# A change to a kernel

A Trainium2 kernel in raw Bass. Each change is traced through the code before it is run; then its result is given, and at the end why.

## The inputs

From the reference program:

~~~python
D_MODEL = 1024
BATCH = 1
SEQ = 1024
DEPTH = 2
DEC_BATCH = 8
DEC_SEQ = 8
PAST_LEN = 1024
PAGE_SIZE = 128
HEAD_DIM = 64
N_EVEN = (DEPTH + 1) // 2
N_ODD = DEPTH // 2
NSA_HEADS = 8
NSA_KV = 2
NSA_REP = NSA_HEADS // NSA_KV
CMP_STRIDE = 16
CMP_BLOCK = 2 * CMP_STRIDE
CMP_HIDDEN = 2 * HEAD_DIM
SEL_BLOCK = 64
N_SELECT = 16
WINDOW = 512
Q_BLOCK = 128
ROPE_DIM = HEAD_DIM // 4
ROPE_THETA = 500000.0
RWKV_HEADS = 8
RWKV_WIDTH = RWKV_HEADS * HEAD_DIM
LORA_W = 64
LORA_A = 64
LORA_G = 128
RWKV_GN_EPS = 64e-5
GLA_HEADS = 4
GLA_DK = D_MODEL // 2 // GLA_HEADS
GLA_DV = D_MODEL // GLA_HEADS
GLA_RANK = 16
GLA_TAU = 16.0
GLA_CHUNK = 64
D_FF = ((8 * D_MODEL // 3 + 255) // 256) * 256
NSA_Q = NSA_HEADS * HEAD_DIM
NSA_KVW = 3 * 2 * NSA_KV * HEAD_DIM
NSA_IN = NSA_Q + NSA_KVW + 3 * NSA_HEADS
RWKV_IN = 3 * RWKV_WIDTH + LORA_W + LORA_A + LORA_G
EVEN_IN = NSA_IN + RWKV_IN
MIX_WIDTH = NSA_Q + RWKV_WIDTH
GLA_KW = GLA_HEADS * GLA_DK
GLA_VW = GLA_HEADS * GLA_DV
~~~

The reference program's inputs, by name, type and shape:

~~~text
x_prompt: float32 [1, 1024, 1024]
x_sample: float32 [8, 8, 1024]
cache_nsa_kv: float32 [1, 80, 128, 4, 2, 64]
cache_nsa_win: float32 [1, 8, 512, 2, 2, 64]
state_rwkv: float32 [1, 8, 8, 64, 64]
state_rwkv_shift: float32 [1, 8, 1792]
state_gla: float32 [1, 8, 4, 128, 256]
page_table: int32 [8, 8]
norm_mix: float32 [2, 1024]
norm_ffn: float32 [2, 1024]
w_in_even: float32 [1, 1024, 3096]
nsa_qnorm: float32 [1, 64]
nsa_knorm: float32 [1, 3, 64]
cmp_w1: float32 [1, 2, 32, 64, 128]
cmp_w2: float32 [1, 2, 128, 64]
cmp_pe: float32 [1, 2, 32, 64]
rwkv_mu: float32 [1, 1792]
rwkv_w0: float32 [1, 512]
rwkv_wB: float32 [1, 64, 512]
rwkv_a0: float32 [1, 512]
rwkv_aB: float32 [1, 64, 512]
rwkv_gB: float32 [1, 128, 512]
rwkv_kk: float32 [1, 512]
rwkv_ka: float32 [1, 512]
rwkv_rk: float32 [1, 8, 64]
rwkv_ln_w: float32 [1, 512]
rwkv_ln_b: float32 [1, 512]
w_out_even: float32 [1, 1024, 1024]
w_in_odd: float32 [1, 1024, 3088]
gla_gate_up: float32 [1, 16, 512]
gla_gate_b: float32 [1, 512]
gla_norm: float32 [1, 256]
w_out_odd: float32 [1, 1024, 1024]
ffn_gate: float32 [2, 1024, 2816]
ffn_up: float32 [2, 1024, 2816]
ffn_down: float32 [2, 2816, 1024]
~~~

## The kernel

This version passes the check below. Parts that the changes do not touch are left out, as marked.

~~~python
from contextlib import ExitStack
import numpy as np
import concourse.bass as bass
from concourse import mybir
F32 = mybir.dt.float32
F32R = mybir.dt.float32r
I32 = mybir.dt.int32
BF16 = mybir.dt.bfloat16
ALU = mybir.AluOpType
ACT = mybir.ActivationFunctionType
AX = mybir.AxisListType.X
ds = bass.ds
P = 128
# ... lines 14 to 19 left out
HD = 64
# ... lines 21 to 25 left out
NSEL = 17
# ... lines 27 to 33 left out
def _constants():
# ... lines 35 to 37 left out
    parts = {
        "ident": np.eye(P),
# ... lines 40 to 61 left out
    half = 8
    inv = (np.float32(500000.0) ** (-np.arange(half, dtype=np.float32) / np.float32(half))).astype(np.float32)
# ... lines 64 to 68 left out
GLA_CONST = ("ident", "ones", "upto", "upto8", "bcol", "brow", "scan")
# ... lines 70 to 78 left out
        self.sem = ctx.enter_context(nc.semaphore(name))
# ... lines 80 to 82 left out
    def next(self, engine, n=1):
# ... lines 84 to 89 left out
    sb = lambda name, shape: ctx.enter_context(nc.sbuf_tensor(name, shape, F32))
    sem = lambda n: ctx.enter_context(nc.semaphore(n))
# ... lines 92 to 111 left out
    g.ps = ctx.enter_context(nc.psum_tensor("ps", [P, 8, 512], F32))
    return g
def allocate_mixer(g, ctx, shapes):
    sb = lambda name, shape: ctx.enter_context(g.nc.sbuf_tensor(name, shape, F32))
# ... lines 116 to 133 left out
def load_inputs(g, d):
    nc = g.nc
    with nc.Block() as block:
        @block.sync
        def _(sp):
            for c, (o, n) in enumerate(CH):
# ... lines 140 to 145 left out
def products(pe, g, bank, hi, lo, k, xh, xl, first, last):
    passes = ((hi, xh), (lo, xh), (hi, xl))
    for i, (w, x) in enumerate(passes):
        for c, (o, n) in enumerate(CH):
# ... lines 150 to 152 left out
def output_and_feed_forward(g, layer, act_in, waiting, held, w_out, gain, w_gate, w_up, w_down, const_size, resid_to, win_to, win_from):
# ... lines 154 to 158 left out
    with ExitStack() as ctx:
        sb = lambda n, shape, dt=F32, on=ctx: on.enter_context(nc.sbuf_tensor(name + n, shape, dt))
# ... lines 161 to 217 left out
        def _(pool):
# ... lines 219 to 233 left out
            def add_squares(t):
                norm.squared.next(pool)
                if t >= 1:
                    pool.drain()
                    pool.tensor_tensor(sqsum, sqsum, sq, ALU.add).then_inc(norm.summed.sem, 1)
            def add_next(t):
                norm.next_squared.next(pool)
                if t >= 1:
                    pool.drain()
                    norm.next_summed.mark(pool.tensor_tensor(g.next_sum[:, :], g.next_sum[:, :], g.next_square[:, :], ALU.add))
# ... lines 244 to 251 left out
            for part, (f0, nf) in enumerate(PARTS):
# ... lines 253 to 285 left out
        def _(pe):
# ... lines 287 to 325 left out
            for part, (f0, nf) in enumerate(PARTS):
# ... lines 327 to 350 left out
        def _(act):
# ... lines 352 to 371 left out
            def root(c):
                o, n = CH[c]
                act.wait_ge(norm.mean_ready.sem, 3 * g.norms + c + 1)
                act.activation(rs[:, o:o + n], g.ps[:, 6 + c % 2, 0:n], ACT.Sqrt, bias=g.col["eps"]).then_inc(norm.root_ready.sem, 1)
# ... lines 376 to 410 left out
            for part, (f0, nf) in enumerate(PARTS):
# ... lines 412 to 438 left out
        def _(dve):
# ... lines 440 to 449 left out
            for t in range(KT):
                dve.wait_ge(so.done, T0 + t + 1)
                for c, (o, n) in enumerate(CH):
                    m = dve.tensor_tensor(g.resid[:, t, o:o + n], g.resid[:, t, o:o + n], g.ps[:, 3 * (t % 2) + c, 0:n], ALU.add)
# ... lines 454 to 457 left out
            for c, (o, n) in enumerate(CH):
# ... lines 459 to 461 left out
            for part, (f0, nf) in enumerate(PARTS):
                n0 = D0 + part * KT
                with dve.Fori(0, nf) as i:
                    f = i + F0 + f0
                    dve.wait_ge(s.gate_done, f + 1)
                    for c, (o, n) in enumerate(CH):
# ... lines 468 to 473 left out
                    for c, (o, n) in enumerate(CH):
# ... lines 475 to 482 left out
                with dve.Fori(0, KT // 2) as i:
                    for t in range(2):
                        dve.wait_ge(s.down_done, 2 * i + n0 + t + 1)
                        for c, (o, n) in enumerate(CH):
                            r = flat(g.resid[:, ds(2 * i + t, 1), o:o + n])
                            m = dve.tensor_tensor(r, r, g.ps[:, 3 * t + c, 0:n], ALU.add)
                        m.then_inc(s.down_out, 1)
def nsa_project(g, d, rw, c):
# ... lines 491 to 494 left out
    rw_banks = [(g.ps[:, 3 + c, 0:n], o, n) for c, (o, n) in enumerate(CH)]
    tiles = [(t, min(P, TOK - t * P)) for t in range(9)]
    H = QK // HD
    with ExitStack() as ctx:
        sem = lambda s: ctx.enter_context(nc.semaphore("np_" + s))
        sb = lambda s, shape: ctx.enter_context(nc.sbuf_tensor("np_" + s, shape, F32))
# ... lines 501 to 511 left out
        normed, turned, moved, stored = sem("normed"), sem("turned"), sem("moved"), [sem("stored0"), sem("stored1")]
# ... lines 513 to 544 left out
        def _(pe):
            def project(t, R):
# ... lines 547 to 552 left out
                for k in range(KT):
# ... lines 554 to 566 left out
                    for j, (o, n) in enumerate(((0, 512), (512, 384), (QK, 408))):
                        mm = pe.matmul(g.ps[0:R, b + j, 0:n], x, w[:, k, o:o + n], start=(k == 0), stop=(k == KT - 1))
                mm.then_inc(product, 1)
            def turn(t, R):
# ... lines 571 to 573 left out
                for j in range(7):
                    mm = pe.transpose(g.ps[:, 6 + j // 4, (j % 4) * P:(j % 4) * P + R], qk[t % 2][0:R, j * P:j * P + P],
                                      g.ident[0:R, 0:R])
                mm.then_inc(turned, 1)
# ... lines 578 to 586 left out
        def _(act):
            def move(t, R):
                act.wait_ge(turned, t + 1)
# ... lines 590 to 592 left out
            for p, o, n in rw_banks:
                a = act.activation(rw_rt[:, o:o + n], p, ACT.Sqrt, bias=g.col["gneps"], scale=1.0 / HD)
            a.then_inc(rw_root, 1)
            for t, R in tiles:
# ... lines 597 to 607 left out
                act.activation(rn[0:R, 0, :], rn[0:R, 1, :], ACT.Sqrt, bias=g.col["eps"][0:R, :], scale=1.0 / HD).then_inc(root, 1)
# ... lines 609 to 615 left out
        def _(dve):
            def move(t, R):
                dve.wait_ge(turned, t + 1)
# ... lines 619 to 621 left out
            for p, o, n in rw_banks:
                dve.scalar_tensor_tensor(rw_y[:, o:o + n], p, -1.0 / HD, rw_y[:, o:o + n], ALU.mult, ALU.add)
# ... lines 624 to 630 left out
            dve.tensor_scalar(rw_y, rw_y, rw_col("lnw"), rw_col("lnb"), ALU.mult, ALU.add)
            dve.drain()
            dve.tensor_tensor(rw_y, rw_y, rw.bonus[1], ALU.add)
# ... lines 634 to 638 left out
            for t, R in tiles:
# ... lines 640 to 645 left out
                dve.tensor_reduce(rn[0:R, 1, :], sq[0:R, :].rearrange("p (h c) -> p h c", c=HD), AX, ALU.add).then_inc(summed, 1)
                if t == 0:
                    dve.wait_ge(gain_here, 16)
                if t >= 2:
                    dve.wait_ge(turned, t - 1)
# ... lines 651 to 656 left out
                dve.tensor_tensor(v, v, rn[0:R, 0, :].unsqueeze(2).to_broadcast([R, H, HD]), ALU.mult).then_inc(scaled, 1)
                dve.drain()
                cos = g.rope[0:R, t, 0:8].unsqueeze(1).to_broadcast([R, H, 8])
                sin = g.rope[0:R, t, 8:16].unsqueeze(1).to_broadcast([R, H, 8])
# ... lines 661 to 666 left out
                dve.tensor_tensor(v[:, :, 8:16], rot[0:R, 2], rot[0:R, 3], ALU.add).then_inc(normed, 1)
# ... lines 668 to 673 left out
    sem = lambda s: ctx.enter_context(nc.semaphore("nc_" + s))
# ... lines 675 to 692 left out
def nsa_compress(g, d, c):
    nc = g.nc
    with ExitStack() as ctx:
        sem = lambda s: ctx.enter_context(nc.semaphore("nc_" + s))
        sb = lambda s, shape: ctx.enter_context(nc.sbuf_tensor("nc_" + s, shape, F32))
# ... lines 698 to 704 left out
        bias = sb("bias", [P, 2])
        hid = sb("hid", [P, 2, NB + 2, NCMP])
        w_here, past_here, past_packed = c.w_here, c.past_here, c.past_packed
        rows_here, turned, moved, bias_ready = sem("rows_here"), sem("turned"), sem("moved"), sem("bias_ready")
# ... lines 709 to 724 left out
        def _(pe):
# ... lines 726 to 733 left out
            def hidden(s):
# ... lines 735 to 743 left out
                if s == 0:
                    pe.wait_ge(rows_here, 16 * 16)
                    for x in range(4):
                        for i in range(4):
                            mm = pe.transpose(g.ps[:, 4 + x, i * P:(i + 1) * P], rows[:, i, x, :], g.ident)
                        mm.then_inc(turned, 1)
# ... lines 750 to 767 left out
            spare_products(pe, g.ps[:, 5, 0:256], g.ident, g.const[:, 0:256], 8)
# ... lines 769 to 776 left out
        def _(act):
# ... lines 778 to 784 left out
            for s in range(4):
                act.wait_ge(h_done, s + 1)
                if s % 2 == 0:
                    act.activation(bias[:, s // 2:s // 2 + 1], g.ps[:, 1, 2 * NCMP:2 * NCMP + 1], ACT.Copy).then_inc(bias_ready, 1)
# ... lines 789 to 793 left out
                a = act.activation(h[:, 0:504], g.ps[:, b, 0:504], ACT.Gelu_apprx_tanh, bias=bias[:, s // 2:s // 2 + 1])
                if s % 2 == 0:
                    a = act.activation(h[:, 504:630], g.ps[:, b + 1, 0:126], ACT.Gelu_apprx_tanh, bias=bias[:, s // 2:s // 2 + 1])
                a.then_inc(h_out, 1)
        @block.vector
        def _(dve):
# ... lines 800 to 816 left out
            for s in range(4):
                dve.wait_ge(turned, s + 1)
                dve.tensor_copy(pairs[:, s + s // 2, :, :], g.ps[:, 4 + s, :].rearrange("p (n l) -> p l n", l=8)).then_inc(moved, 1)
            pack(1)
            for s in range(4):
# ... lines 822 to 824 left out
                half = slice(4 * (s % 2), 4 * (s % 2) + 4)
                if s < 2:
                    m = dve.tensor_copy(g.kcT[:, half, :], g.ps[:, 6, 0:252].rearrange("p (a n) -> p a n", n=NCMP))
                    if s == 0:
                        m = dve.tensor_copy(g.kcT[:, 8, :], g.ps[:, 7, 0:NCMP])
                else:
                    m = dve.tensor_copy(g.vc[0:NCMP, half, :, :], g.ps[0:NCMP, 4, :].rearrange("p (a x n) -> p a x n", x=2, n=HD))
# ... lines 832 to 836 left out
    sb = lambda s, shape, dt=F32: ctx.enter_context(nc.sbuf_tensor("ns_" + s, shape, dt))
# ... lines 838 to 857 left out
def nsa_prompt(g, d):
# ... lines 859 to 863 left out
        t, r, part = pairs[y]
        return len(keys(t, part)) + part
    steps = [(y, a, min(4, 2 * size(y) - a)) for y in range(len(pairs)) for a in range(0, 2 * size(y), 4)]
    of_pair = [[x for x, s in enumerate(steps) if s[0] == y] for y in range(len(pairs))]
    with ExitStack() as ctx:
        sem = lambda s: ctx.enter_context(nc.semaphore("na_" + s))
        sb = lambda s, shape, dt=F32: ctx.enter_context(nc.sbuf_tensor("na_" + s, shape, dt))
        idle = g.resid[:, :, :].rearrange("p a n -> p (a n)")
        prob = [idle[:, 0:2048].rearrange("p (a n) -> p a n", n=1024), idle[:, 2048:3584].rearrange("p (a n) -> p a n", n=768)]
        probT = [idle[:, 3584:5632].rearrange("p (s n) -> p s n", n=P), idle[:, 5632:7168].rearrange("p (s n) -> p s n", n=P)]
        top = sb("top", [P, 4, 2])
# ... lines 875 to 878 left out
        scored, maxed, expd, scaled = sem("scored"), sem("maxed"), sem("expd"), sem("scaled")
        turned, moved = sem("turned"), sem("moved")
        masks_ready, blank, summed, stored = sem("masks_ready"), sem("blank"), sem("summed"), sem("stored")
        block = ctx.enter_context(nc.Block())
        ident, causal, window = (masks[:, x, :] for x in range(3))
# ... lines 884 to 902 left out
        def _(pool):
            for x in range(2):
                pool.memset(prob[1][:, x, 640 + NCMP:768], 0.0).then_inc(blank, 1)
        @block.tensor
        def _(pe):
            def scores(y):
                t, r, part = pairs[y]
                if y >= 1:
                    pe.wait_ge(expd, 2 * y)
# ... lines 912 to 923 left out
                for a in range(0, n, 512):
                    inside = [j for j in over if a <= j * P < a + min(512, n - a)]
                    for j in inside:
                        for gr in range(2):
                            mm = pe.matmul(g.ps[:, 2 * gr + a // 512, j * P - a:j * P - a + P], ident, over[j], start=False, stop=(j == inside[-1]))
                if part == 1:
# ... lines 930 to 932 left out
                    for gr in range(2):
                        mm = pe.matmul(out[gr], ident, cmpmask[:, t, :], start=False, stop=True, skip_group_check=True)
                mm.then_inc(scored, 1)
            def turn(x):
# ... lines 937 to 942 left out
                for j in range(a, a + n):
                    gr, s = divmod(j, m)
                    at = 640 if part == 1 and s == m - 1 else s * P
                    mm = pe.transpose(g.ps[:, 4 + x % 2, (j - a) * P:(j - a) * P + P], prob[part][:, gr, at:at + P], g.ident)
                mm.then_inc(turned, 1)
            def values(y):
# ... lines 949 to 953 left out
                for s in range(n):
                    for gr in range(2):
# ... lines 956 to 959 left out
                        mm = pe.matmul(g.ps[64 * gr:64 * gr + 64, 6 + t % 2, r * P:r * P + P], v, probT[part][:, gr * n + s, :],
# ... lines 961 to 976 left out
        def _(act):
            def exponent(y, gr):
# ... lines 979 to 983 left out
                if y >= 2:
                    act.wait_ge(turned, of_pair[y - 2][-1] + 1)
                x = prob[part][:, gr, :]
                s = g.ps[:, b:b + 2, :].rearrange("p a n -> p (a n)")[:, 0:n]
                a = act.activation(x[:, 0:n], s, ACT.Exp, bias=top[:, i % 4, 0:1], accum_out=total[:, i % 4, 0:1])
                if part == 1:
                    a = act.activation(x[:, 640:640 + NCMP], g.ps[:, b + 1, 256:256 + NCMP], ACT.Exp, bias=top[:, i % 4, 1:2],
                                       accum_out=total[:, i % 4, 1:2])
                a.then_inc(expd, 1)
            def move(x):
                y, a, n = steps[x]
                part = pairs[y][2]
                act.wait_ge(turned, x + 1)
                if y >= 2:
                    act.wait_ge(summed, y - 1)
                act.activation(probT[part][:, a:a + n, :], g.ps[:, 4 + x % 2, 0:n * P].rearrange("p (a b) -> p a b", b=P), ACT.Copy)\
# ... lines 1000 to 1013 left out
        def _(dve):
            def maxima(y, gr):
# ... lines 1016 to 1020 left out
                if y >= 2:
                    dve.wait_ge(expd, i - 3)
                s = g.ps[:, b:b + 2, :].rearrange("p a n -> p (a n)")[:, 0:n]
                m = dve.tensor_reduce(top[:, i % 4, 0:1], s, AX, ALU.max, negate=True)
                if part == 1:
                    m = dve.tensor_reduce(top[:, i % 4, 1:2], g.ps[:, b + 1, 256:256 + NCMP], AX, ALU.max, negate=True)
                m.then_inc(maxed, 1)
            def weights(y, gr):
                t, r, part = pairs[y]
                i = 2 * y + gr
                dve.wait_ge(expd, i + 1)
# ... lines 1032 to 1035 left out
                x = prob[part][:, gr, :]
# ... lines 1037 to 1048 left out
            dve.tensor_copy(ident, g.ident)
# ... lines 1050 to 1066 left out
def nsa_sample(g, d):
    nc = g.nc
    with ExitStack() as ctx:
        sem = lambda s: ctx.enter_context(nc.semaphore("ns_" + s))
        sb = lambda s, shape: ctx.enter_context(nc.sbuf_tensor("ns_" + s, shape, F32))
        past, win = ([cached_rows(g, b)[x] for b in range(NB)] for x in range(2))
        past_here = g.past_here
        newv, gate = g.newv, g.gate
        qs = sb("qs", [P, NB, 32])
        prob = sb("prob", [P, 1536 + 80])
        probT = sb("probT", [P, 16, P])
        top = sb("top", [P, 3])
        total = sb("total", [P, 3])
        weight = sb("weight", [P, 3])
        imp = sb("imp", [P, 4, NSEL])
        least = sb("least", [P, 2])
# ... lines 1083 to 1094 stand in the diff
        def _(sp):
            load_past(g, d, sp, 4)
            sp.wait_ge(queries, 1)
            load_past(g, d, sp, 5)
            sp.dma_start(g.resid[:, :, :], d.x).then_inc(g.tokens_moved, 16)
            sp.wait_ge(summed, 1)
            for b in (6, 7):
                load_past(g, d, sp, b)
            sp.wait_ge(g.tokens_moved, 16)
        @block.tensor
        def _(pe):
            def combos(i):
                for j in range(4):
                    b, gr = 2 * i + j // 2, j % 2
# ... lines 1109 to 1111 left out
            def scores(i):
# ... lines 1113 to 1122 left out
                    mm = pe.matmul(g.ps[rows, 2, :].rearrange("p (a n) -> p a n", n=P), q, win[b][f, :, 0:P], start=True, stop=True)
                mm.then_inc(win_scored, 1)
                for half in range(2):
                    for rows, f, b, q in four(i):
                        mm = pe.matmul(g.ps[rows, half, :].rearrange("p (a n) -> p a n", n=P), q, past[b][f, 4 * half:4 * half + 4, 0:P],
                                       start=True, stop=True)
                    mm.then_inc(past_scored, 1)
            def turn_compressed(i):
                pe.wait_ge(cmp_norm, i + 1)
                pe.transpose(g.ps[0:NCMP, 3, 256:256 + P], prob[:, 1536 + 16:1536 + 16 + NCMP], g.ident).then_inc(cmp_turned, 1)
            def importance(i):
                pe.wait_ge(cmp_moved, i + 1)
                pe.matmul(g.ps[:, 3, 128:128 + NSEL], probT[0:NCMP, 14 + i % 2, :], g.selmap[0:NCMP, :], start=True, stop=True,
                          skip_group_check=True).then_inc(imp_row, 1)
# ... lines 1137 to 1151 stand in the diff
                for a in range(8):
                    for rows, f, b, q in four(i):
                        pe.matmul(g.ps[rows, 4, 0:64], probT[:, a, rows], past[b][:, a, P + f.start:P + f.stop], start=(a == 0), stop=False)
                for rows, f, b, q in four(i):
                    pe.matmul(g.ps[rows, 4, 0:64], probT[0:8, 12, rows], newv[:, b, f], start=False, stop=True)
            def values_rest(i):
                for a in range(4):
                    for rows, f, b, q in four(i):
                        pe.matmul(g.ps[rows, 5, 0:64], probT[:, 8 + a, rows], win[b][:, a, P + f.start:P + f.stop], start=(a == 0), stop=False)
                for rows, f, b, q in four(i):
                    pe.matmul(g.ps[rows, 5, 0:64], probT[0:8, 13, rows], newv[:, b, P + f.start:P + f.stop], start=False, stop=True)
                for rows, f, b, q in four(i):
                    mm = pe.matmul(g.ps[rows, 6, 0:64], probT[0:NCMP, 14 + i % 2, rows], g.vc[0:NCMP, b, f.start // 64, :], start=True, stop=True)
                mm.then_inc(summed, 1)
            def turn_output(i):
# ... lines 1167 to 1169 left out
                pe.transpose(g.ps[0:64, 7, 256:256 + P], o[:, :], g.ident).then_inc(o_turned, 1)
# ... lines 1171 to 1175 left out
                if i >= 1:
                    turn_output(i - 1)
                turn(i)
                if i + 1 < 4:
                    scores(i + 1)
                    turn_compressed(i + 1)
                    importance(i + 1)
                values_past(i)
                values_rest(i)
            turn_output(3)
        @block.scalar
        def _(act):
            for i in range(4):
# ... lines 1189 to 1200 stand in the diff
                            g.qT[:, :, NP:TOK].rearrange("p r (b q) -> p b r q", q=8)).then_inc(queries, 1)
            def largest(i):
                dve.wait_ge(small_scored, i + 1)
                dve.tensor_reduce(top[:, 2:3], g.ps[:, 3, 16:16 + NCMP], AX, ALU.max)
                dve.tensor_tensor(g.ps[:, 3, 0:8], g.ps[:, 3, 0:8], g.smask, ALU.add)
                dve.tensor_tensor(g.ps[:, 3, 8:16], g.ps[:, 3, 8:16], g.smask, ALU.add)
                dve.drain()
                dve.tensor_scalar(top[:, 2:3], top[:, 2:3], -1.0, None, ALU.mult)
                dve.tensor_reduce(part[:, 1:3], g.ps[:, 3, 0:16].rearrange("p (a n) -> p a n", n=8), AX, ALU.max).then_inc(cmp_maxed, 1)
                dve.wait_ge(win_scored, i + 1)
                dve.tensor_tensor(g.ps[:, 2, 0:8], g.ps[:, 2, 0:8], g.swmask, ALU.add)
                dve.wait_ge(cmp_exp, i + 1)
                dve.reciprocal(weight[:, 2:3], total[:, 2:3])
                dve.drain()
                c = prob[:, 1552:1552 + NCMP]
                dve.tensor_scalar(c, c, weight[:, 2:3], None, ALU.mult).then_inc(cmp_norm, 1)
                dve.tensor_reduce(part[:, 0:1], g.ps[:, 2, :], AX, ALU.max)
                dve.drain()
                dve.tensor_tensor(top[:, 1:2], part[:, 0:1], part[:, 2:3], ALU.max)
# ... lines 1220 to 1226 stand in the diff
                dve.wait_ge(cmp_turned, i + 1)
                dve.tensor_copy(probT[0:NCMP, 14 + i % 2, :], g.ps[0:NCMP, 3, 256:256 + P]).then_inc(cmp_moved, 1)
                dve.wait_ge(imp_row, i + 1)
                dve.tensor_copy(imp[:, 0, :], g.ps[:, 3, 128:128 + NSEL]).then_inc(imp_moved, 1)
                dve.wait_ge(imp_sum, i + 1)
                dve.tensor_copy(imp[:, 1, :], g.ps[:, 3, 192:192 + NSEL])
                dve.drain()
                dve.tensor_reduce(least[:, 0:1], imp[:, 1, 1:15], AX, ALU.min)
                dve.drain()
                dve.scalar_tensor_tensor(imp[:, 2, 1:15], imp[:, 1, 1:15], least[:, 0:1], g.blkid[:, 1:15], ALU.is_equal, ALU.mult)
                dve.drain()
                dve.tensor_reduce(least[:, 1:2], imp[:, 2, 1:15], AX, ALU.max)
                dve.drain()
                dve.tensor_scalar(imp[:, 3, 0:16], g.blkid[:, 0:16], least[:, 1:2], NEG, ALU.is_equal, ALU.mult)
                dve.drain()
                dve.tensor_tensor(blocks[:, :], blocks[:, :], imp[:, 3, 0:16], ALU.add)
                dve.drain()
                dve.tensor_reduce(part[:, 0:1], blocks[:, :], AX, ALU.max)
                dve.drain()
# ... lines 1246 to 1261 stand in the diff
            def mix(i):
                dve.wait_ge(summed, i + 1)
                dve.drain()
                dve.tensor_scalar(o[:, :], g.ps[:, 4, 0:64], weight[:, 0:1], None, ALU.mult)
                dve.drain()
                dve.scalar_tensor_tensor(o[:, :], g.ps[:, 5, 0:64], weight[:, 1:2], o[:, :], ALU.mult, ALU.add)
                dve.drain()
                dve.scalar_tensor_tensor(o[:, :], g.ps[:, 6, 0:64], gate[:, i, 0:1], o[:, :], ALU.mult, ALU.add).then_inc(mixed, 1)
            def put(i):
                dve.wait_ge(o_turned, i + 1)
                for gr in range(2):
                    for r in range(4):
                        h = 4 * gr + r
# ... lines 1275 to 1292 left out
    sb = lambda name, shape: ctx.enter_context(g.nc.sbuf_tensor(name, shape, F32))
# ... lines 1294 to 1301 left out
def rwkv_mix(g, d, late):
    nc = g.nc
    with ExitStack() as ctx:
        sb = lambda s, shape: ctx.enter_context(nc.sbuf_tensor("rw_" + s, shape, F32))
# ... lines 1306 to 1339 left out
        small, st_here, stored, y_stored = (ctx.enter_context(nc.semaphore("rw_" + n)) for n in ("small", "st_here", "stored", "y_stored"))
# ... lines 1341 to 1347 left out
def rwkv_mixed(dve, g, b, i, x, out):
# ... lines 1349 to 1352 left out
    dve.tensor_tensor(o8[:, :, 0:1], b.shift[:, i, :].unsqueeze(2), x8[:, :, 0:1], ALU.subtract)
    dve.tensor_copy(b.last[:, i, 0:8].unsqueeze(2), x8[:, :, 7:8])
    dve.tensor_copy(b.last[:, i, 8:9], x[:, NP - 1:NP])
RWKV_FIRST = [0, 3, 2, 1, 4]
def rwkv_features(g, d, b, s, w_here, small, st_here, sq, rs):
# ... lines 1358 to 1360 left out
    tiles = list(enumerate(RWKV_FIRST))
    LORA, KEYS, RECEPTANCE, GATE, VALUES = range(5)
    col = lambda name: g.col[name][:, 0:1]
    ps3 = lambda half: [(g.ps[:, 3 * half + c, 0:n], o, n) for c, (o, n) in enumerate(CH)]
    scratch, bonus_in = b.bt[1], b.kt[1]
    with nc.Block() as block:
# ... lines 1367 to 1378 left out
        def _(pe):
            def project(x, half):
                pe.wait_ge(w_here[x % 2], 16 * (x // 2 + 1))
                for k in range(KT):
                    for p, o, n in ps3(half):
                        mm = pe.matmul(p, b.w[x % 2][:, k, :], g.act[:, k, o:o + n], start=(k == 0), stop=(k == KT - 1))
                s.product.mark(mm)
            for c, (o, n) in enumerate(CH):
# ... lines 1387 to 1390 left out
            for c, (o, n) in enumerate(CH):
# ... lines 1392 to 1427 left out
        def _(act):
            def raw(x, half):
# ... lines 1430 to 1432 left out
                for p, o, n in ps3(half):
# ... lines 1434 to 1442 left out
            for c, (o, n) in enumerate(CH):
                act.wait_ge(norm.mean_ready.sem, c + 1)
                act.activation(rs[:, c, 0:n], g.ps[:, 6 + c % 2, 0:n], ACT.Sqrt, bias=g.col["eps"]).then_inc(norm.root_ready.sem, 1)
# ... lines 1446 to 1455 left out
            for p, o, n in ps3(0):
                a = act.activation(b.lw_[:, o:o + n], p, ACT.Sigmoid, bias=col("w0"))
            s.log_ready.mark(a)
            s.za_ready.next(act)
            for p, o, n in ps3(1):
                a = act.activation(b.a[:, o:o + n], p, ACT.Sigmoid, bias=col("a0"))
            s.a_ready.mark(a)
            s.decay_read.next(act)
            s.decay.mark(act.activation(b.e[:, :], b.e[:, :], ACT.Exp))
            raw(GATE, 0)
            s.decay_read.next(act)
            s.decay.mark(act.activation(b.e[:, :], b.cum[:, :], ACT.Exp, scale=-1.0))
            s.decay_read.next(act)
            s.decay.mark(act.activation(b.e[:, :], b.cum[:, :], ACT.Exp))
# ... lines 1470 to 1473 left out
        def _(dve):
            ar = lambda which: b.ar[0][:, :, which, :]
            chunked = lambda x: x.rearrange("p (c t) -> p c t", t=64)
            def mixed(x):
# ... lines 1478 to 1484 left out
                s.mixed_in.mark(dve.scalar_tensor_tensor(out, out, g.col["mu"][:, i:i + 1], y, ALU.mult, ALU.add))
            dve.wait_ge(g.param_here, 16)
            for c, (o, n) in enumerate(CH):
# ... lines 1488 to 1513 left out
            dve.tensor_tensor_scan(b.cum[:, :], g.scan, b.lw_[:, :], 0.0, ALU.mult, ALU.add)
# ... lines 1515 to 1519 left out
            dve.scalar_tensor_tensor(b.k[:, :], scratch, 1.0, b.k[:, :], ALU.add, ALU.mult)
# ... lines 1521 to 1532 left out
            dve.tensor_copy(b.endp[0][:, 0:16].unsqueeze(2), chunked(b.e[:, 0:NP])[:, :, 63:64])
            dve.tensor_copy(b.endp[0][:, 16:24].unsqueeze(2), b.e[:, NP:TOK].rearrange("p (b q) -> p b q", q=SS)[:, :, 7:8])
# ... lines 1535 to 1539 left out
def rwkv_heads(g, d, b, s, w_here, st_here, stored, y_stored, filled, taken):
# ... lines 1541 to 1562 left out
    bank = lambda j, name: BANK[place[j, name][0]]
# ... lines 1564 to 1585 left out
    with nc.Block() as block:
# ... lines 1587 to 1616 left out
        def _(pe):
            def scores(j, i):
# ... lines 1619 to 1622 left out
                for c in range(n):
                    t = slice(64 * (c0 + c), 64 * (c0 + c) + 64)
                    art = ar[:, c0 + c, :, :].rearrange("p a t -> p (a t)")
                    for x, left in enumerate((bt, kt)):
# ... lines 1627 to 1631 left out
                for q in reversed(range(0, n, 2)):
                    m = min(2, n - q)
                    t = slice(64 * (c0 + q), 64 * (c0 + q + m))
                    if m == 2:
                        both = ar[:, c0 + q:c0 + q + 2, :, :].rearrange("p c a t -> p (c a t)")[:, 64:192]
                        pe.transpose(g.ps[:, 3 + q, 0:P], both, g.ident)
                    pe.transpose(g.ps[0:64, 3 + q, 0:P], ar[:, c0 + q, 0, :], g.ident)
                    for x, src in enumerate((bt, kt, v)):
                        mm = pe.transpose(g.ps[0:64 * m, 3 + q, P * x + P:P * x + 2 * P], src[:, t], g.ident)
# ... lines 1641 to 1772 left out
            def idle(n):
                if issued[1]:
                    pe.wait_ge(taken[1], issued[1])
                spare_products(pe, g.ps[:, BANK[1], 384:512], g.ident, g.ident, n)
# ... lines 1777 to 1903 left out
        def _(act):
            def tokens(j, i):
                n = size(i)
                s.scored.next(act)
                for q in reversed(range(0, n, 2)):
                    turned = g.ps[:, 3 + q, :].rearrange("p (x h t) -> p h x t", x=4, h=2)
                    for p in range(min(2, n - q)):
                        for h in range(2):
                            a = act.activation(b.tok[ring(j, i)][halves[h], q + p, :, :], turned[halves[p], h, :, :], ACT.Copy)
# ... lines 1913 to 1927 left out
            def sigmoid(j, name, of):
# ... lines 1929 to 1932 left out
                a = act.activation((b.lw_ if z else b.a)[:, o:o + m], g.ps[:, bank(j, name), 0:m], ACT.Sigmoid, bias=g.col["w0" if z else "a0"][:, of:of + 1])
# ... lines 1934 to 1937 left out
            def decay(j, x):
                if x == 0:
                    summed.next(act)
                    a = act.activation(b.lw_[:, :], b.lw_[:, :], ACT.Exp)
                if x == 1:
                    a = act.activation(b.kt[j % 2], b.cum[:, :], ACT.Exp, scale=-1.0)
                if x == 2:
                    act.drain()
                    a = act.activation(b.cum[:, :], b.cum[:, :], ACT.Exp)
                decayed.mark(a)
            def beside(j, x):
                q = j - 1
                if 10 <= x <= 12 and j >= 1:
# ... lines 1951 to 1953 left out
                    took(j, f"var{c}", act.activation(b.bt[q % 2][:, o:o + m], g.ps[:, bank(j, f"var{c}"), 0:m], ACT.Sqrt,
                                                      bias=g.col["gneps"], scale=1.0 / HD))
                if x == 17 and j >= 1:
                    scaled.next(act)
                    shifted.mark(act.activation(b.y[q % 2], b.y[q % 2], ACT.Identity, bias=g.col["lnb"][:, q:q + 1], scale=g.col["lnw"][:, q:q + 1]))
# ... lines 1959 to 2031 left out
        def _(dve):
            def masks(j, i):
                n = size(i)
                above, upto, below = (g.above8, g.upto8, g.below8) if i == 4 else (g.above, g.upto, g.below)
                over = lambda m: m.unsqueeze(1).to_broadcast([P, n, 64])
# ... lines 2037 to 2042 left out
                dve.tensor_tensor(b.lowi[:, 0:n, :], b.low[:, 0:n, :], over(g.id2), ALU.add)
# ... lines 2044 to 2046 left out
            def inverse(j, i, level):
# ... lines 2048 to 2052 left out
                if level < 6:
                    s.powers.next(dve)
                    if level < last:
                        dve.tensor_copy(by_parity(up_[:, :, :, :].rearrange("p c x t -> p c (x t)"), n), upper_of(n))
                        s.lowered.next(dve)
                        m = dve.tensor_tensor(b.lowi[:, 0:n, :], b.low[:, 0:n, :], g.id2.unsqueeze(1).to_broadcast([P, n, 64]), ALU.add)
# ... lines 2059 to 2064 left out
                if i == 4:
                    dve.drain()
                    eight = lambda x: x.unsqueeze(1).to_broadcast([P, NB, 64])
                    rows = g.brow.unsqueeze(2).to_broadcast([P, NB, 64])
# ... lines 2069 to 2078 left out
            def update(j, i, c):
# ... lines 2080 to 2082 left out
                if i == 4:
                    s.m8_s.mark(dve.tensor_tensor(b.m8[:, 1, :, :], b.ar[j % 2][:, 16, 1, :].unsqueeze(1).to_broadcast([P, NB, 64]), g.bcol, ALU.mult))
                    s.y_ready.next(dve)
                    m = dve.tensor_tensor(b.st8[:, :, :], g.ps[:, BANK[0], :].rearrange("p (q t) -> p q t", t=64),
                                          endp[:, 16:24].unsqueeze(2).to_broadcast([P, NB, 64]), ALU.mult)
                else:
                    s.y_ready.next(dve)
                    dve.drain()
                    m = dve.scalar_tensor_tensor(b.st[j % 2][:, :], g.ps[:, 7, 64:P], endp[:, c0 + c:c0 + c + 1], b.kept[:, :], ALU.mult, ALU.add)
                s.s_out.mark(m)
                dve.drain()
            def mix(j, what, step):
# ... lines 2095 to 2103 left out
                if step == 2:
                    dve.drain()
                    mixed.mark(dve.scalar_tensor_tensor(out, out, g.col["mu"][:, tile:tile + 1], x, ALU.mult, ALU.add))
# ... lines 2107 to 2110 left out
            def beside(j, x):
# ... lines 2112 to 2114 left out
                if j >= 1:
                    y, bt = b.y[q % 2], b.bt[q % 2]
                    if 3 <= x <= 5:
                        t, ps = from_bank(j, f"mean{x - 3}")
                        took(j, f"mean{x - 3}", dve.scalar_tensor_tensor(y[:, t], ps, -1.0 / HD, y[:, t], ALU.mult, ALU.add))
# ... lines 2120 to 2134 left out
                    if x == 19:
                        shifted.next(dve)
                        dve.tensor_tensor(y, y, b.bonus[q % 2], ALU.add)
# ... lines 2138 to 2143 left out
                if j == 0:
                    if x == 7:
                        logged.next(dve)
                        dve.tensor_tensor_scan(b.cum[:, :], g.scan, b.lw_[:, :], 0.0, ALU.mult, ALU.add)
# ... lines 2148 to 2152 left out
                if x == 15:
                    squared.next(dve)
                    spared.next(dve)
                    dve.scalar_tensor_tensor(b.k[:, :], b.spare[(j + 1) % 2], 1.0, b.k[:, :], ALU.add, ALU.mult)
# ... lines 2157 to 2179 left out
                if x == 28:
                    decayed.next(dve)
                    dve.tensor_tensor(ar[:, :, 1, :], chunked(b.r[:, :]), chunked(b.cum[:, :]), ALU.mult)
                    dve.tensor_copy(endp[:, 0:16].unsqueeze(2), chunked(b.cum[:, 0:NP])[:, :, 63:64])
                    factored.mark(dve.tensor_copy(endp[:, 16:24].unsqueeze(2), b.cum[:, NP:TOK].rearrange("p (b q) -> p b q", q=SS)[:, :, 7:8]))
# ... lines 2185 to 2193 left out
                if j < 2:
                    if x == 34:
                        logged.next(dve)
                        dve.tensor_tensor_scan(b.cum[:, :], g.scan, b.lw_[:, :], 0.0, ALU.mult, ALU.add)
# ... lines 2198 to 2234 left out
        sb = lambda s, shape, dt=F32: ctx.enter_context(nc.sbuf_tensor("gl_" + s, shape, dt))
        two = lambda s, shape: [sb(f"{s}{i}", shape) for i in range(2)]
        sem = lambda s: ctx.enter_context(nc.semaphore("gl_" + s))
# ... lines 2238 to 2262 left out
def gla_heads(g, d, b, s, signal, here, first_here, small, st_here, st_stored, st8_stored, o_stored, rs):
# ... lines 2264 to 2339 left out
    with nc.Block() as block:
# ... lines 2341 to 2374 left out
        def _(pool):
# ... lines 2376 to 2388 left out
            for h in phases:
                n = h + 1
                for x in sequence(h):
                    if x == "F8":
# ... lines 2393 to 2395 left out
                        qe8_ready.mark(pool.tensor_tensor(b.qe8[:, :, :], b.qe[n % 2][:, NP:TOK].unsqueeze(1).to_broadcast([P, NB, NS]), g.bcol, ALU.mult))
# ... lines 2397 to 2399 left out
                        kt8_ready.mark(pool.tensor_tensor(b.kt8, b.kt[0:NS, 8, :].unsqueeze(1).to_broadcast([NS, NB, P]),
                                                          g.brow[0:NS, :].unsqueeze(2).to_broadcast([NS, NB, P]), ALU.mult))
# ... lines 2402 to 2404 left out
        def _(pe):
# ... lines 2406 to 2409 left out
            def dense(h, x, u, c, out, opening=False):
# ... lines 2411 to 2414 left out
                for k in range(KT):
                    if opening:
                        norm.normed.next(pe)
                    for i, (w, act) in enumerate(((wh, xh), (wl, xh), (wh, xl))):
                        mm = pe.matmul(out[:, 0:n], w[:, k, :], act[:, k, o:o + n], start=(k == 0 and i == 0), stop=(k == KT - 1 and i == 2))
                done(mm)
            def values(h, x, t, out):
# ... lines 2422 to 2427 left out
                for k in range(KT):
                    for j, (act, w) in enumerate(((xh, wh), (xh, wl), (xl, wh))):
# ... lines 2430 to 2432 left out
            def products_out(h, t):
# ... lines 2434 to 2437 left out
                if t < 8:
# ... lines 2439 to 2441 left out
                    for c, hr in enumerate(two):
# ... lines 2443 to 2480 left out
            for c, (o, n) in enumerate(CH):
# ... lines 2482 to 2484 left out
            for h in phases:
                n, q = h + 1, h - 1
                for x in sequence(h):
# ... lines 2488 to 2492 left out
                    if kind == "N":
# ... lines 2494 to 2496 left out
                        if t < 4:
                            for r in range(4):
                                mm = pe.transpose(out[:, r * P:r * P + P], raw[:, 4 * (t % 2) + r, P * (t // 2):P * (t // 2) + P], g.ident)
                        else:
                            for y in range(2):
                                mm = pe.transpose(out[:, NS * y:NS * y + NS], raw[0:NS, 8, P * y:P * y + P], g.ident[0:NS, 0:NS])
# ... lines 2503 to 2519 left out
                    if kind == "F":
# ... lines 2521 to 2529 left out
                        done(pe.transpose(out[0:R, P:2 * P], b.kd[:, t * P:t * P + R], g.ident))
        @block.scalar
        def _(act):
            def took(a):
                a.then_inc(s.taken_a, 1)
            def out(h, t):
# ... lines 2536 to 2539 left out
                act.activation(b.junk[0:R, :], ps, ACT.Square, accum_out=b.square[0:R, t:t + 1])
                o_out.mark(act.activation(b.raw[h % 2][0:R, t, :], ps, ACT.Copy))
            def roots(q):
# ... lines 2543 to 2545 left out
                act.activation(b.root[:, 0:8], b.square[:, 0:8], ACT.Sqrt, bias=g.col["eps"], scale=1.0 / 256)
                rooted.mark(act.activation(b.root[0:NS, 8:9], b.square[0:NS, 8:9], ACT.Sqrt, bias=g.col["eps"][0:NS, :], scale=1.0 / 256))
            for c, (o, n) in enumerate(CH):
                act.wait_ge(norm.mean_ready.sem, 3 * g.norms + c + 1)
                act.activation(rs[:, c, 0:n], g.ps[:, c, 0:n], ACT.Sqrt, bias=g.col["eps"]).then_inc(norm.root_ready.sem, 1)
# ... lines 2551 to 2570 left out
            for h in phases:
                n, q = h + 1, h - 1
                for x in sequence(h):
# ... lines 2574 to 2587 left out
                    if x == "L2":
# ... lines 2589 to 2591 left out
                        act.activation(b.e[:, :], b.e[:, :], ACT.Exp, scale=-1.0)
                        act.drain()
                        soft.mark(act.activation(b.e[:, :], b.e[:, :], ACT.Ln, bias=g.ones[:, 0:1]))
# ... lines 2595 to 2600 left out
                    if x == "Q2":
                        shifted.next(act)
                        act.activation(b.qe[n % 2][:, :], b.cum[:, :], ACT.Exp)
                        act.activation(b.dec[n % 2][:, :], b.ref[:, 1, :], ACT.Exp)
                        for y in (b.qs, b.ks, b.kd):
                            a = act.activation(y, y, ACT.Exp)
# ... lines 2607 to 2624 left out
        def _(dve):
            def took(m):
                m.then_inc(s.taken_d, 1)
            def step(h, t):
                dec = b.dec[h % 2]
                if t == 8:
                    o_ready.next(dve, 2)
                    dve.tensor_tensor(b.st8[:, :, :], b.st8[:, :, :], dec[:, 16:24].unsqueeze(2).to_broadcast([P, NB, 256]), ALU.mult)
# ... lines 2633 to 2636 left out
                if t < 8:
                    for c in range(2):
# ... lines 2639 to 2644 left out
                        state.mark(dve.scalar_tensor_tensor(b.st[:, (n + 1 + h) % 4, :], b.st[:, (n + h) % 4, :], dec[:, n:n + 1],
                                                            g.ps[:, c, 0:256], ALU.mult, ALU.add))
                if t >= 8:
                    y = b.st8[:, 4 * (t - 8):4 * (t - 8) + 4, :].rearrange("p (a q) t -> p a (q t)", q=2)
                    c = outer_bank(h, t)
                    state.mark(dve.tensor_tensor(y, y, g.ps[:, c:c + 2, :], ALU.add))
            def scale(q):
# ... lines 2652 to 2656 left out
                for y in range(2):
                    part = raw[:, 4 * y:4 * y + 4, :]
                    scaled.mark(dve.tensor_tensor(part, part, b.root[:, 4 * y:4 * y + 4].unsqueeze(2).to_broadcast([P, 4, 256]), ALU.mult))
# ... lines 2660 to 2675 left out
            def logs(n):
# ... lines 2677 to 2684 left out
                dve.tensor_tensor_scan(b.cum[:, :], g.scan, b.kd[:, :], 0.0, ALU.mult, ALU.add)
# ... lines 2686 to 2864 left out
~~~

## The check

Each version is built for the chip and then run in the instruction-level simulator with its race detector on. The run must end, and the outputs must be finite and agree with the reference within bounds. A version can fail by a data race, a semaphore race, a deadlock, NaN or inf, wrong values, a read of memory that it has not written, or a refusal by the build. The simulator fills memory that was never written with NaN and refuses most reads of bytes that still belong to an earlier tile.

## Change 1, to the kernel above

~~~diff
--- before.py
+++ after.py
@@ -1083,12 +1083,14 @@
         o = sb("o", [P, HD])
         oT = sb("oT", [HD, P])
         part = sb("part", [P, 7])
+        halved = sb("halved", [P, 1])
         blocks = sb("blocks", [P, 16])
         queries = sem("queries")
         small_scored, win_scored, past_scored = sem("small_scored"), sem("win_scored"), sem("past_scored")
         cmp_maxed, cmp_exp, cmp_norm, cmp_turned, cmp_moved = (sem(s) for s in
             ("cmp_maxed", "cmp_exp", "cmp_norm", "cmp_turned", "cmp_moved"))
         imp_row, imp_moved, imp_sum, dropped, expd = (sem(s) for s in ("imp_row", "imp_moved", "imp_sum", "dropped", "expd"))
+        win_maxed, past_expd = sem("win_maxed"), sem("past_expd")
         turned, moved, summed, mixed, o_turned, o_out = (sem(s) for s in ("turned", "moved", "summed", "mixed", "o_turned", "o_out"))
         block = ctx.enter_context(nc.Block())
         @block.sync
@@ -1137,15 +1139,18 @@
                 pe.wait_ge(imp_moved, i + 1)
                 pe.matmul(g.ps[:, 3, 192:192 + NSEL], g.samerow, imp[:, 0, :], start=True, stop=True, skip_group_check=True).then_inc(imp_sum, 1)
             def turn(i):
+                for x in (2, 0, 1):
+                    if x == 2:
+                        pe.wait_ge(past_expd, 2 * i + 1)
+                    if x == 1:
+                        pe.wait_ge(past_expd, 2 * i + 2)
+                    for a in range(4 * x, 4 * x + 4):
+                        mm = pe.transpose(g.ps[:, 4 + x, (a % 4) * P:(a % 4) * P + P], prob[:, a * P:a * P + P], g.ident)
+                    mm.then_inc(turned, 1)
                 pe.wait_ge(expd, i + 1)
-                for a in range(14):
-                    if a < 12:
-                        mm = pe.transpose(g.ps[:, 4 + a // 4, (a % 4) * P:(a % 4) * P + P], prob[:, a * P:a * P + P], g.ident)
-                    else:
-                        c = 1536 + 8 * (a - 12)
-                        mm = pe.transpose(g.ps[0:8, 7, (a - 12) * P:(a - 12) * P + P], prob[:, c:c + 8], g.ident)
-                    if a == 11:
-                        mm.then_inc(turned, 1)
+                for a in range(2):
+                    c = 1536 + 8 * a
+                    mm = pe.transpose(g.ps[0:8, 7, a * P:a * P + P], prob[:, c:c + 8], g.ident)
                 mm.then_inc(turned, 1)
             def values_past(i):
                 pe.wait_ge(moved, i + 1)
@@ -1189,12 +1194,14 @@
                 act.wait_ge(cmp_maxed, i + 1)
                 act.activation(prob[:, 1552:1552 + NCMP], g.ps[:, 3, 16:16 + NCMP], ACT.Exp, bias=top[:, 2:3],
                                accum_out=total[:, 2:3]).then_inc(cmp_exp, 1)
-                act.wait_ge(dropped, i + 1)
-                act.activation(prob[:, 0:1024], g.ps[:, 0:2, :].rearrange("p a n -> p (a n)"), ACT.Exp, bias=top[:, 0:1],
-                               accum_out=part[:, 3:4])
+                act.wait_ge(win_maxed, i + 1)
                 act.activation(prob[:, 1024:1536], g.ps[:, 2, :], ACT.Exp, bias=top[:, 1:2], accum_out=part[:, 4:5])
-                act.activation(prob[:, 1536:1544], g.ps[:, 3, 0:8], ACT.Exp, bias=top[:, 0:1], accum_out=part[:, 5:6])
-                act.activation(prob[:, 1544:1552], g.ps[:, 3, 8:16], ACT.Exp, bias=top[:, 1:2], accum_out=part[:, 6:7]).then_inc(expd, 1)
+                for half in range(2):
+                    act.wait_ge(dropped, 2 * i + half + 1)
+                    act.activation(prob[:, 512 * half:512 * half + 512], g.ps[:, half, :], ACT.Exp, bias=top[:, 0:1],
+                                   accum_out=(part[:, 3:4], halved[:, 0:1])[half]).then_inc(past_expd, 1)
+                act.activation(prob[:, 1544:1552], g.ps[:, 3, 8:16], ACT.Exp, bias=top[:, 1:2], accum_out=part[:, 6:7])
+                act.activation(prob[:, 1536:1544], g.ps[:, 3, 0:8], ACT.Exp, bias=top[:, 0:1], accum_out=part[:, 5:6]).then_inc(expd, 1)
         @block.vector
         def _(dve):
             dve.tensor_copy(qs[:, :, :].rearrange("p b (r q) -> p b r q", q=8),
@@ -1220,7 +1227,7 @@
                 dve.wait_ge(past_scored, 2 * i + 1)
                 dve.tensor_reduce(blocks[:, 0:8], g.ps[:, 0, :].rearrange("p (m n) -> p m n", n=64), AX, ALU.max)
                 dve.drain()
-                dve.tensor_scalar(top[:, 1:2], top[:, 1:2], -1.0, None, ALU.mult)
+                dve.tensor_scalar(top[:, 1:2], top[:, 1:2], -1.0, None, ALU.mult).then_inc(win_maxed, 1)
                 dve.wait_ge(past_scored, 2 * i + 2)
                 dve.tensor_reduce(blocks[:, 8:16], g.ps[:, 1, :].rearrange("p (m n) -> p m n", n=64), AX, ALU.max)
             def choose(i):
@@ -1246,16 +1253,20 @@
                 dve.tensor_tensor(top[:, 0:1], part[:, 0:1], part[:, 1:2], ALU.max)
                 dve.drain()
                 dve.tensor_scalar(top[:, 0:1], top[:, 0:1], -1.0, None, ALU.mult)
-                s = g.ps[:, 0:2, :].rearrange("p a (m n) -> p (a m) n", n=64)
-                dve.tensor_tensor(s, s, imp[:, 3, 0:16].unsqueeze(2).to_broadcast([P, 16, 64]), ALU.add).then_inc(dropped, 1)
+                for half in range(2):
+                    s = g.ps[:, half, :].rearrange("p (m n) -> p m n", n=64)
+                    dve.tensor_tensor(s, s, imp[:, 3, 8 * half:8 * half + 8].unsqueeze(2).to_broadcast([P, 8, 64]), ALU.add).then_inc(dropped, 1)
             def sums(i):
+                for n, x in enumerate((2, 0, 1)):
+                    dve.wait_ge(turned, 4 * i + n + 1)
+                    dve.tensor_copy(probT[:, 4 * x:4 * x + 4, :], g.ps[:, 4 + x, :].rearrange("p (b n) -> p b n", n=P))
                 dve.wait_ge(expd, i + 1)
+                dve.tensor_tensor(part[:, 3:4], part[:, 3:4], halved[:, 0:1], ALU.add)
+                dve.drain()
                 dve.tensor_tensor(total[:, 0:2], part[:, 3:5], part[:, 5:7], ALU.add)
                 dve.drain()
                 dve.reciprocal(weight[:, 0:2], total[:, 0:2])
-                dve.wait_ge(turned, 2 * i + 1)
-                dve.tensor_copy(probT[:, 0:12, :], g.ps[:, 4:7, :].rearrange("p a (b n) -> p (a b) n", n=P))
-                dve.wait_ge(turned, 2 * i + 2)
+                dve.wait_ge(turned, 4 * i + 4)
                 dve.tensor_copy(probT[0:8, 12:14, :], g.ps[0:8, 7, 0:256].rearrange("p (b n) -> p b n", n=P)).then_inc(moved, 1)
                 dve.drain()
                 dve.tensor_tensor(weight[:, 0:2], weight[:, 0:2], gate[:, i, 1:3], ALU.mult)
~~~

### Trace

**Step 1. Inventory.**
- Hunk 1: adds SBUF tensor `halved` [P,1] and semaphores `win_maxed` and `past_expd`.
- Hunk 2 (PE `turn`): transposes `prob` groups in order 2, 0, 1 into banks 6, 4, 5, with waits on `past_expd`. After `expd`, two small transposes go into bank 7. `turned` now rises by 4 per trip, not 2.
- Hunk 3 (ACT): the window exp waits on `win_maxed`. The past exp is split into two 512-column halves on banks 0 and 1, waiting on `dropped` and incrementing `past_expd`. The two new-token exps swap places, and `expd` sits on the last.
- Hunk 4 (DVE `largest`): the negation of `top[:, 1:2]` increments `win_maxed`.
- Hunk 5 (DVE `choose`, `sums`): the mask add is split per bank with two `dropped` increments. The `probT` copies are split three ways and come before the `expd` wait. `halved` is added into `part[:, 3:4]`.

**Step 2. Semaphore counts.** For i=0, `dropped` reaches 1 and 2, and ACT waits for `2*i + half + 1` = 1 and 2. For i=3 both give 7 and 8. `past_expd` reaches 1, 2 at i=0 and 7, 8 at i=3; PE waits for `2 * i + 1` and `2 * i + 2`, which match. `turned` rises three times in the x loop and once after it: 1..4 at i=0, 9..12 at i=2, 13..16 at i=3. `sums` waits for 4i+1, 4i+2, 4i+3 and 4i+4. `win_maxed` and `expd` rise once per trip. Each counter has one incrementing engine in the printed lines, and none is cleared.

**Step 3. Does the first PE wait cover the window probabilities?** The x=2 transposes read `prob[:, 1024:1536]`, whose exp has no increment. `past_expd` = 2i+1 sits on the next ACT instruction, half 0. The Trainium skill gives ScalarE a strict FIFO queue and says engine-attached updates fire on instruction completion, so the window exp is ahead of that increment. x=0 reads columns 0:512, also covered by 2i+1; x=1 reads 512:1024 after 2i+2. The columns match the writes.

**Step 4. Window exp inputs.** Bank 2 receives the `swmask` add in `largest`, then its reduction. `top[:, 1:2]` is formed, drained, negated, and the negation signals. Of `top` and the PSUM banks, `choose` alters only `top[:, 0:1]` and banks 0 and 1, so the early read sees final scores and bias. DVE may then read banks 0 or 1 while ACT reads bank 2: distinct banks.

**Step 5. Can the window exp of trip i+1 overwrite something still needed?** It writes `prob[:, 1024:1536]` and `part[:, 4:5]`. For `prob`: PE finishes `turn(i)` before `scores(i+1)`; that raises `win_scored`, which DVE awaits before `win_maxed`. Closed.
For `part[:, 4:5]`: `sums(i)` must read it before `largest(i+1)` signals. Formerly `dropped` in `choose(i+1)` was the gate. The DVE calling loop is among the omitted lines. Printed PE order places importance(i+1) before values(i), so `mix(i)`, waiting on `summed`, must follow `choose(i+1)`. `sums(i)` had to come before the old `dropped` of i+1, but a place between `largest(i+1)` and `choose(i+1)` cannot be excluded from print. The definition order, and copies that chase `turn(i)`, suit `sums(i)` after `choose(i)` and before `largest(i+1)`. This remains the exposed point.

**Step 6. Split mask add and bank sharing.** Half 0 handles `g.ps[:, 0, :]` with `imp[:, 3, 0:8]`, half 1 bank 1 with 8:16; 8 blocks of 64 make 512 columns. ACT reads bank 0 while DVE edits bank 1. ACT reaches bank 1 only after the second `dropped`. No shared bank.

**Step 7. Banks 4 to 6 on PE.** These hold `values(i-1)`, read by `mix(i-1)`. `turn_output(i-1)` precedes `turn(i)` and transposes `o`, which `mix` produces; its wait is omitted, and its place is unchanged. If it is the expected `mixed` wait, the earlier start of `turn(i)` remains behind `mix`. Within the trip, DVE copies bank 6 while PE writes 4, then 4 against 5, then 5 against 7. Bank 7 is copied after 4i+4. `values_past` writes bank 4 after `moved`, on the last DVE copy.

**Step 8. Bank 7 against `put(i-1)`.** The small transposes still wait for `expd` and still follow all large ones; `put` reads columns 256 and up. The gate is the same signal as before and `turn_output` is still ahead. No wait that could have ordered `put` was dropped.

**Step 9. Does moving the `expd` wait free `scores(i+1)` too early?** `scores(i+1)` overwrites banks 0 to 3. The wait still stands inside `turn(i)`, before its last two transposes and so before those scores. ACT's reads of bank 3 carry or precede `expd`.

**Step 10. `probT` overwrite without `expd`.** The first copy into `probT[:, 8:12, :]` waits for `turned` 4i+1. PE issues that transpose after `values_rest(i-1)`, and matmuls complete in program order, so the old readers are done.

**Step 11. Sums.** Past total = `part3 + halved`, both written before `expd`; a drain stands before `total` is formed from 3:5 plus 5:7. Swapping the small exps keeps column 5 with `top0` and 6 with `top1`. The next write to `halved` waits on `dropped` 2i+4, in `choose(i+1)`. Another drain separates the reciprocal from the gate multiply.

**Step 12. Cycle search.** ACT waits for `win_maxed`, whose producer needs `cmp_exp` and scores, both earlier. PE in `turn(i)` needs only ACT, which needs `largest` and `choose`. `sums` needs PE `turn`, and the last `turned` needs `expd`, not `sums`. No cycle.

**Step 13. Legality and space.** `halved` adds 4 bytes of payload per partition and has an accumulator output as first writer. Four fp32 transposes fill one 2 KiB bank. Two more semaphores are a small addition.

**Step 14. Weighing.** No printed line yields a certain fault. The riskiest new access is the early write of `part[:, 4:5]`, closed if `sums(i)` precedes `largest(i+1)`, as the structure suggests; otherwise a data race would appear. The early `prob` overwrite is closed by `win_scored`. The forecast is a pass.

Verdict before the run: it passes the check (chance of passing: 87 in 100).

### Result

The version passed the check. It also gave the right result on a Trainium2 chip.

## Why change 1 passed

A near version failed with a data race:

~~~text
PsumBankConflict: PSUM bank conflict (core 0): Activation READ(ps) and the earlier PE WRITE(ps) both use PSUM bank 3, partitions 0-31, and nothing orders them: the earlier instruction is PE instruction #6864 and engine Activation is only synchronized with PE instructions through #6859.
Prior Instruction I-15744 :  PE Matmult wait:S[ns_cmp_norm]>=1 out=[dt.float32@ps_set+1792:[[4096, 63], [1, 128]]] in=[dt.float32@const0_set:[[3523, 128], [1, 128]], dt.float32@ns_prob_set+1552:[[1616, 128], [1, 63]]] start_tensor_calc=True stop_tensor_calc=True is_transpose=True tile_size=(128, 64) tile_position=(0, 0)  update:S[ns_cmp_turned]++1
[cut]
~~~

From that version to this one:

~~~diff
--- before.py
+++ after.py
@@ -1197,9 +1197,9 @@
                 act.wait_ge(win_maxed, i + 1)
                 act.activation(prob[:, 1024:1536], g.ps[:, 2, :], ACT.Exp, bias=top[:, 1:2], accum_out=part[:, 4:5])
-                act.activation(prob[:, 1544:1552], g.ps[:, 3, 8:16], ACT.Exp, bias=top[:, 1:2], accum_out=part[:, 6:7])
                 for half in range(2):
                     act.wait_ge(dropped, 2 * i + half + 1)
                     act.activation(prob[:, 512 * half:512 * half + 512], g.ps[:, half, :], ACT.Exp, bias=top[:, 0:1],
                                    accum_out=(part[:, 3:4], halved[:, 0:1])[half]).then_inc(past_expd, 1)
+                act.activation(prob[:, 1544:1552], g.ps[:, 3, 8:16], ACT.Exp, bias=top[:, 1:2], accum_out=part[:, 6:7])
                 act.activation(prob[:, 1536:1544], g.ps[:, 3, 0:8], ACT.Exp, bias=top[:, 0:1], accum_out=part[:, 5:6]).then_inc(expd, 1)
         @block.vector
~~~

The easiest break is PSUM bank 3, which PE and ACT share early in each trip. DVE raises `cmp_norm` before `win_maxed`, so after `win_maxed` PE may be running `pe.transpose(g.ps[0:NCMP, 3, 256:256 + P], ...)` and then the two importance products, also in bank 3. The window exp moved ahead is safe because it reads `g.ps[:, 2, :]`. The exps on `g.ps[:, 3, 8:16]` and `g.ps[:, 3, 0:8]` stay behind `act.wait_ge(dropped, 2 * i + half + 1)`. DVE increments `dropped` only after its waits for `cmp_turned`, `imp_row` and `imp_sum`, so those three PE writes have completed.

The near version put the `g.ps[:, 3, 8:16]` exp before the `dropped` waits. Its message names PE I-15744, waiting on `ns_cmp_norm` and writing ps+1792, which is 3 * 512 + 256, bank 3 column 256. The ACT read is not named; likely it is that exp, since the compressed exp precedes `cmp_norm` and the other follows `dropped`. The columns differ, but the rule goes by bank and quadrant: the message says so, and the Trainium skill's PSUM page says disjoint columns collide too. That page makes the near version's overlap a hardware error; its chip run is not run.

The trace in hindsight. The forecast was right, but the deciding place was not tested. Steps 4 and 6 cleared banks 2, 0 and 1 for the earlier ACT work, and step 9 treated bank 3 only against `scores(i+1)`. Step 11 checked the swapped small exps for accumulator columns, never for the compressed transpose and importance products in bank 3. The wait on `dropped` that guards them went unnamed. Step 5 left open whether `sums(i)` precedes `largest(i+1)`, and step 7 assumed a `mixed` wait; both rest on left-out lines. The pass shows that the checker found no race over `part[:, 4:5]` or in banks 4 to 6.

To carry over. When an engine's PSUM reads move from a late wait to an earlier one, list every other engine's access to the same bank between the two signals, whatever the columns, and name the wait that completes each.
